# A change to a kernel

A Trainium2 kernel in Tile for eight cores. Each change is traced through the code before it is run; then its result is given, and at the end why.

## The inputs

From the reference program:

~~~python
D_MODEL = 1024
BATCH = 1
SEQ = 256
DEPTH = 2
N_A = DEPTH // 2
N_B = DEPTH - N_A
N_DENSE = (DEPTH + 1) // 2
N_MOE = DEPTH // 2
LA_HEADS = 8
LA_DK = 128
LA_DV = 128
QK_W = LA_HEADS * LA_DK
V_W = LA_HEADS * LA_DV
QKV_W = 2 * QK_W + V_W
A_PROJ_W = QKV_W + V_W + 2 * LA_HEADS
CONV_W = 4
CHUNK = 64
SW_HEADS = 16
SW_KV_HEADS = 4
SW_GROUP = SW_HEADS // SW_KV_HEADS
SW_HD = 64
Q_W = SW_HEADS * SW_HD
KV_W = SW_KV_HEADS * SW_HD
WINDOW = 128
BLOCK = 128
N_BUCKETS = 32
MAX_DIST = 128
D_FF = 3584
N_EXPERTS = 8
TOP_K = 2
EPS = 1e-6
NEG_INF = -1e30
kernel_name = "yoco_gdn_swa_sink_moe"
_drawn_inputs = setup_float32
def setup_float32(seed: int = 0) -> dict:
    key = jax.random.key(0)
    ks = iter(jax.random.split(key, 32))
    D = D_MODEL
    def nrm(shape, scale):
        return jax.random.normal(next(ks), shape, jnp.float32) * scale
    def gain(shape):
        return 1.0 + nrm(shape, 0.02)
    x = nrm((BATCH, SEQ, D), 1.0)
    a_norm = gain((N_A, D))
    a_w_in = nrm((N_A, D, A_PROJ_W), D ** -0.5)
    a_conv = nrm((N_A, CONV_W, QKV_W), CONV_W ** -0.5)
    a_log_decay = jnp.log(jax.random.uniform(next(ks), (N_A, LA_HEADS), jnp.float32, 1.0, 16.0))
    dt = jnp.exp(jax.random.uniform(next(ks), (N_A, LA_HEADS), jnp.float32,
                                    math.log(1e-3), math.log(1e-1)))
    a_dt_bias = dt + jnp.log(-jnp.expm1(-dt))
    a_out_norm = gain((N_A, LA_DV))
    a_w_out = nrm((N_A, V_W, D), V_W ** -0.5)
    kv_norm = gain((D,))
    kv_w = nrm((D, 2 * KV_W), D ** -0.5)
    k_norm = gain((SW_HD,))
    b_norm = gain((N_B, D))
    b_w_q = nrm((N_B, D, Q_W), D ** -0.5)
    q_norm = gain((N_B, SW_HD))
    b_sinks = nrm((N_B, SW_HEADS), 1.0)
    b_w_o = nrm((N_B, Q_W, D), Q_W ** -0.5)
    rel_bias = nrm((N_BUCKETS, SW_HEADS), 0.5)
    ffn_norm = gain((DEPTH, D))
    dense_w_gate = nrm((N_DENSE, D, D_FF), D ** -0.5)
    dense_w_up = nrm((N_DENSE, D, D_FF), D ** -0.5)
    dense_w_down = nrm((N_DENSE, D_FF, D), D_FF ** -0.5)
    moe_router = nrm((N_MOE, D, N_EXPERTS), D ** -0.5)
    moe_w_gate = nrm((N_MOE, N_EXPERTS, D, D_FF), D ** -0.5)
    moe_w_up = nrm((N_MOE, N_EXPERTS, D, D_FF), D ** -0.5)
    moe_w_down = nrm((N_MOE, N_EXPERTS, D_FF, D), D_FF ** -0.5)
    return {"x": x, "a_norm": a_norm, "a_w_in": a_w_in, "a_conv": a_conv,
            "a_log_decay": a_log_decay, "a_dt_bias": a_dt_bias, "a_out_norm": a_out_norm,
            "a_w_out": a_w_out, "kv_norm": kv_norm, "kv_w": kv_w, "k_norm": k_norm,
            "b_norm": b_norm, "b_w_q": b_w_q, "q_norm": q_norm, "b_sinks": b_sinks,
            "b_w_o": b_w_o, "rel_bias": rel_bias, "ffn_norm": ffn_norm,
            "dense_w_gate": dense_w_gate, "dense_w_up": dense_w_up, "dense_w_down": dense_w_down,
            "moe_router": moe_router, "moe_w_gate": moe_w_gate, "moe_w_up": moe_w_up,
            "moe_w_down": moe_w_down}
def setup_float32(seed=0):
    import zlib
    import numpy as np
    out = dict(_drawn_inputs(seed))
    spreads = {}
    factors = {'k_norm': 4.7, 'b_norm': 5.383, 'q_norm': 8.0, 'b_sinks': 22.081}
    for name, (base, spread) in spreads.items():
        noise = np.random.default_rng([zlib.crc32(name.encode()), seed]).standard_normal(out[name].shape)
        drawn = base * np.exp(spread * noise) if base else spread * noise
        out[name] = __import__('jax').numpy.asarray(drawn.astype(out[name].dtype))
    for name, factor in factors.items():
        out[name] = (out[name] * factor).astype(out[name].dtype)
    return out
def setup_inputs():
    return {k: jnp.asarray(v).astype(jnp.bfloat16) for k, v in setup_float32(0).items()}
~~~

## The kernel

This version passes the check below. Parts that the changes do not touch are left out, as marked.

~~~python
import ml_dtypes
import numpy as np
import concourse.bass as bass
from concourse import mybir
BF = mybir.dt.bfloat16
F16 = mybir.dt.float16
F32 = mybir.dt.float32
I32 = mybir.dt.int32
A = mybir.ActivationFunctionType
OP = mybir.AluOpType
AX = mybir.AxisListType
P = 128
G8 = [list(range(8))]
EPS = 1e-6
def input_shard_spec():
    a = ("core_a", "core_b", "hbm")
    return {
        "moe_w_gate": (None, a, None, None),
        "moe_w_up": (None, a, None, None),
        "moe_w_down": (None, a, None, None),
        "dense_w_gate": (None, None, a),
        "dense_w_up": (None, None, a),
# ... lines 23 to 27 left out
def _t5_bucket(dist):
    n = np.maximum(dist, 0)
    safe = np.maximum(n, 1).astype(np.float32)
    large = 16 + (np.log(safe / 16) / np.log(128 / 16) * 16).astype(np.int32)
    large = np.minimum(large, 31)
    return np.where(n < 16, n, large).astype(np.int32)
# ... lines 34 to 51 left out
def kernel(tc, ins, outs):
    nc = tc.nc
    ins = {n: h[tuple(slice(None) for _ in h.shape)] for n, h in ins.items()}
    c16_np, c32_np, oh_np, neg_np = _consts()
    c16_d = nc.inline_tensor(c16_np, name="c16tab")
    c32_d = nc.inline_tensor(c32_np, name="c32tab")
    oh_d = nc.inline_tensor(oh_np, name="ohtab")
    neg_d = nc.inline_tensor(neg_np, name="negtab")
    pid = nc.partition_id()
    from contextlib import ExitStack
    es = ExitStack()
    with es:
# ... lines 64 to 67 left out
        dr = es.enter_context(tc.tile_pool(name="dr", bufs=1, space=bass.MemoryType.DRAM))
        def ps(name, shape=(P, 512), dt=F32):
            return pp.tile(list(shape), dt, tag="ps", name=name)
        def gate_on(dma, on):
            tc.add_manual_dep(
                dma.ins, on.ins.name,
                mybir.DependencyInfo(mybir.DependencyClass.Sync, mybir.DependencyReason.DATA),
                reason="window")
# ... lines 76 to 78 left out
        def phase(name, side="right"):
            p = tc.sbuf_pool(name=name, bufs=1, reuse_waits="tile", side=side)
            pools.append(p)
            return p.__enter__()
        def end_phase():
            pools.pop().__exit__(None, None, None)
        wD = phase("dense")
        sp = phase("gdn", "left")
        x = sp.tile([P, 2, 1024], BF, name="x", tag="x")
        c16 = cp.tile([P, c16_np.shape[1]], F16, name="c16")
        c32 = cp.tile([P, c32_np.shape[1]], F32, name="c32")
        rowsA = sp.tile([8, P], BF, name="rowsA")
        rowsB = [sp.tile([5, P], BF, name=f"rowsB{j}") for j in range(3)]
        rowsC = sp.tile([34, P], BF, name="rowsC")
        bc = sp.tile([P, 4], BF, name="bc")
        rb = sp.tile([32, 2], BF, name="rb")
        win = ins["a_w_in"][0]
        wba = sp.tile([P, 8, 16], BF, name="wba")
        wqkv = sp.tile([P, 8, 3, P], BF, name="wqkv")
        wz = sp.tile([P, 8, P], BF, name="wz")
        nc.gpsimd.dma_start(out=rowsA[:], in_=ins["a_norm"][0].rearrange("(k p) -> k p", p=P))
        identb = cp.tile([P, P], BF, name="identb")
        nc.gpsimd.memset(identb[:], 0.0)
        nc.gpsimd.affine_select(out=identb[:], in_=identb[:], compare_op=OP.not_equal, fill=1.0, base=0, pattern=[[-1, P]], channel_multiplier=1)
        def cols_of(off, n):
            return win[:, bass.ds(pid * (P if n > 1 else 1) + off, n)].rearrange("(k p) f -> p k f", p=P)
        nc.sync.dma_start(out=x[:, 0, :], in_=ins["x"][0][0:P, :])
        nc.scalar.dma_start(out=x[:, 1, :], in_=ins["x"][0][P:2 * P, :])
        nc.gpsimd.dma_start(out=rowsB[2][4:5, :], in_=ins["a_out_norm"][0:1, :])
        nc.gpsimd.dma_start(out=rowsC[0:16, :], in_=ins["ffn_norm"].rearrange("l (k p) -> (l k) p", p=P))
        nc.gpsimd.dma_start(out=rowsC[16:24, :], in_=ins["kv_norm"].rearrange("(k p) -> k p", p=P))
        nc.gpsimd.dma_start(out=rowsC[24:32, :], in_=ins["b_norm"][0].rearrange("(k p) -> k p", p=P))
        nc.gpsimd.dma_start(out=rowsC[32:33, :].rearrange("o (r f) -> o r f", r=2), in_=ins["q_norm"][0:1, :].unsqueeze(1).to_broadcast([1, 2, 64]))
        nc.gpsimd.dma_start(out=rowsC[33:34, :].rearrange("o (r f) -> o r f", r=2), in_=ins["k_norm"].unsqueeze(0).unsqueeze(1).to_broadcast([1, 2, 64]))
        def conv_rows(j):
            nc.sync.dma_start(out=rowsB[j][0:4, :], in_=ins["a_conv"][0][:, bass.ds(pid * P + j * 1024, P)])
        conv_rows(1)
        nc.sync.dma_start(out=wqkv[:, :, 1, :], in_=cols_of(1024, P))
        nc.sync.dma_start(out=wba[:], in_=win[:, 4096:4112].rearrange("(k p) f -> p k f", p=P))
        nc.sync.dma_start(out=bc[:, 0:1], in_=ins["a_log_decay"][0:1, bass.ds(pid, 1)].partition_broadcast(P))
        nc.sync.dma_start(out=bc[:, 1:2], in_=ins["a_dt_bias"][0:1, bass.ds(pid, 1)].partition_broadcast(P))
        nc.sync.dma_start(out=wqkv[:, :, 0, :], in_=cols_of(0, P))
        conv_rows(0)
# ... lines 122 to 126 left out
        xo = sp.tile([32, 1024], BF, name="xo")
        nc.sync.dma_start(out=xo[:], in_=ins["x"][0][bass.ds(pid * 32, 32), :])
        wout = sp.tile([P, 1024], BF, name="wout")
        nc.sync.dma_start(out=wout[:], in_=ins["a_w_out"][0])
        dgu = wD.tile([P, 8, 2, 448], BF, name="dgu")
        nc.sync.dma_start(out=dgu[:, :, 0, :], in_=ins["dense_w_gate"][0].rearrange("(k p) f -> p k f", p=P))
        nc.sync.dma_start(out=dgu[:, :, 1, :], in_=ins["dense_w_up"][0].rearrange("(k p) f -> p k f", p=P))
        ddn = wD.tile([P, 4, 1024], BF, name="ddn")
        nc.sync.dma_start(out=ddn[:, 0:3, :], in_=ins["dense_w_down"][0][0:384, :].rearrange("(k p) f -> p k f", p=P))
        nc.sync.dma_start(out=ddn[0:64, 3, :], in_=ins["dense_w_down"][0][384:448, :])
        nc.gpsimd.memset(ddn[64:128, 3, :], 0.0)
        wmix = wD.tile([P, 8, P], BF, name="wmix")
        wq = sp.tile([P, 8, P], BF, name="wq")
        nc.sync.dma_start(out=wq[:], in_=ins["b_w_q"][0].rearrange("(k p) f -> p k f", p=P))
        oh = sp.tile([32, 383], F16, name="oh")
        nc.sync.dma_start(out=oh[:], in_=oh_d[:, :])
        neg = sp.tile([1, 383], BF, name="neg")
        nc.sync.dma_start(out=neg[:], in_=neg_d[0:1, :])
        wkk = sp.tile([P, 8, 64], BF, name="wkk")
        wv = sp.tile([P, 8, 64], BF, name="wv")
        pid2 = pid // 2
        kvw = ins["kv_w"]
        nc.sync.dma_start(out=wkk[:], in_=kvw[:, bass.ds(pid2 * 64, 64)].rearrange("(k p) f -> p k f", p=P))
        nc.sync.dma_start(out=wv[:], in_=kvw[:, bass.ds(pid2 * 64 + 256, 64)].rearrange("(k p) f -> p k f", p=P))
        wo = wA.tile([P, 1024], BF, name="wo", tag="wo")
        nc.sync.dma_start(out=wo[:], in_=ins["b_w_o"][0])
        wr = wA.tile([P, 8, 8], BF, name="wr")
        nc.sync.dma_start(out=wr[:], in_=ins["moe_router"][0].rearrange("(k p) e -> p k e", p=P))
        gu_dmas, gu = [], []
        dn_dmas = []
        def load_gu(i, on=None, js=(0, 1), ks=(0, 8)):
            if len(gu) == i:
                gu.append(gp.tile([P, 2, 8, 256], BF, tag="gu", name=f"gu{i}"))
            for j in js:
                d = nc.sync.dma_start(
                    out=gu[i][:, j, ks[0]:ks[1]],
                    in_=ins[("moe_w_gate", "moe_w_up")[j]][0, 0][ks[0] * P:ks[1] * P, i * 256:(i + 1) * 256].rearrange("(k p) f -> p k f", p=P))
                if on is not None:
                    gate_on(d, on)
        dn_pieces = [(q, f + a, n) for q in range(4) for f in range(0, 28, 7) for a, n in ((0, 4), (4, 3))]
        def load_dn(on, n):
            for _ in range(n):
                q, f, m = dn_pieces.pop(0)
                d = nc.sync.dma_start(
                    out=dn[q][:, f:f + m, :],
                    in_=ins["moe_w_down"][0, 0][f * P:(f + m) * P, q * 256:(q + 1) * 256].rearrange("(k p) f -> p k f", p=P))
                if on is not None:
                    gate_on(d, on)
        pieces = [(i, j, k) for i in range(11) for j in range(2) for k in (0, 4)]
        def nxt(on, n):
            for _ in range(n):
                if pieces:
                    i, j, k = pieces.pop(0)
                    load_gu(i, on, (j,), (k, k + 4))
                else:
                    load_dn(on, 1)
        nxt(None, 7)
        ident = c16[:, 0:128]
        trile32 = c32[:, 0:128]
        trist16 = cp.tile([P, P], F16, name="trist16")
        iota = cp.tile([P, 256], F16, name="iota")
        blkb = cp.tile([P, P], BF, name="blkb")
        antib = cp.tile([P, P], BF, name="antib")
        onesb = cp.tile([P, P], BF, name="onesb")
        nc.vector.memset(onesb[:], 1.0)
        onesw = cp.tile([P, 512], BF, name="onesw")
        nc.vector.memset(onesw[:], 1.0)
        ones16 = cp.tile([P, P], F16, name="ones16")
        nc.vector.memset(ones16[:], 1.0)
        epsc = cp.tile([P, 1], F32, name="epsc")
        nc.vector.memset(epsc[:], EPS)
        onec = cp.tile([P, 1], F32, name="onec")
        nc.vector.memset(onec[:], 1.0)
        lnsc = cp.tile([P, 1], F32, name="lnsc")
        nc.vector.memset(lnsc[:], float(np.log(P ** -0.5)))
        nc.scalar.copy(c16[:, 0:P], identb[:])
        id32 = cp.tile([P, P], F32, name="id32")
        nc.scalar.copy(id32[:], identb[:])
        def bcast(ap, shape):
            return ap.to_broadcast(shape)
        cols = cp.tile([P, 64], F32, name="cols")
        def gain_cols(rt, n, parts):
            prow = ps("prow", (P, 64), BF)
            nc.tensor.transpose(prow[:, 0:n], rt[0:n, :], identb[0:n, 0:n])
            for d, s0, m in parts:
                nc.vector.tensor_copy(cols[:, d:d + m], prow[:, s0:s0 + m])
        def warm(n, at=3, on=None):
            for i in range(n):
                pw = ps("pwarm")
                mm = nc.tensor.matmul(pw[:], onesb[:], onesw[:], start=True, stop=True)
                if i == at and on is not None:
                    on(mm)
        ss = sp.tile([P, 2], F32, name="ss")
        rs = sp.tile([P, 2], F32, name="rs")
        xs = sp.tile([P, 2, 1024], F16, name="xs", tag="xs")
        xnT = sp.tile([P, 8, 256], F16, name="xnT")
        ss2 = sp.tile([P, 2], F32, name="ss2")
        xq = sp.tile([P, 512], BF, name="xq")
        warm(4)
        nc.scalar.activation(xs[:, 0, 0:512], x[:, 0, 0:512], A.Square, accum_out=ss[:, 0:1])
        nc.vector.scalar_tensor_tensor(xq[:], x[:, 0, 512:1024], 1.0, x[:, 0, 512:1024], op0=OP.mult, op1=OP.mult,
                                       accum_out=ss2[:, 0:1])
        pts = []
        for T in range(2):
            for k2 in range(4):
                if T == 0:
                    pts.append(ps("pt", (P, 512), BF))
                for kk in range(2):
                    k = k2 * 2 + kk
                    nc.tensor.transpose(pts[k2][:, kk * 256 + T * 128:kk * 256 + T * 128 + 128],
                                        x[:, T, k * 128:(k + 1) * 128], identb[:])
            if T == 0:
                gain_cols(rowsA, 8, [(0, 0, 8)])
        nc.vector.tensor_scalar(ss[:, 0:1], ss[:, 0:1], ss2[:, 0:1], None, op0=OP.add)
        nc.scalar.activation(xs[:, 1, :], x[:, 1, :], A.Square, accum_out=ss[:, 1:2])
        def xev(k):
            src = pts[k // 2][:, k % 2 * 256:k % 2 * 256 + 256]
            if k in (5, 7):
                nc.scalar.activation(xnT[:, k, :], src, A.Copy, scale=cols[:, k:k + 1])
            else:
                nc.vector.tensor_scalar(xnT[:, k, :], src, cols[:, k:k + 1], None, op0=OP.mult)
# ... lines 248 to 255 left out
        qkvp = sp.tile([P, 3, 260], F16, name="qkvp")
        nc.gpsimd.memset(qkvp[:, :, 0:4], 0.0)
        dcw = sp.tile([P, 3, 4, P], F16, name="dcw")
        def mkdcw(j):
            nc.gpsimd.tensor_tensor(dcw[:, j], bcast(ident.unsqueeze(1), [P, 4, P]),
                                    bcast(cols[:, 40 + 4 * j:44 + 4 * j].unsqueeze(2), [P, 4, P]), op=OP.mult)
        pjs = {}
        def proj(j, ks=(0, 1, 2, 3, 4, 5, 7, 6)):
            if j not in pjs:
                pjs[j] = ps("pj", (P, 256))
            for k in ks:
                nc.tensor.matmul(pjs[j][:], wqkv[:, k, j, :], xnT[:, k, :], start=(k == 0), stop=(k == 6))
        mkdcw(1)
        proj(1, (0, 1, 2, 5, 3))
        prs = ps("prs", (P, 256))
        for T in range(2):
            nc.tensor.matmul(prs[:, T * 128:(T + 1) * 128], bcast(rs[:, T:T + 1], [P, P]), id32[:], start=True, stop=True)
        proj(1, (4, 7, 6))
        pba = ps("pba", (P, 2, 2, 8))
        for T in range(2):
            for k in range(8):
                nc.tensor.matmul(pba[:, T].rearrange("p f j -> p (f j)"), xnT[:, k, T * 128:(T + 1) * 128], wba[:, k, :],
                                 start=(k == 0), stop=(k == 7))
        rsB = sp.tile([P, 256], F32, name="rsB")
        nc.scalar.copy(rsB[:], prs[:])
        def conv_in(j):
            nc.vector.tensor_tensor(qkvp[:, j, 4:260], pjs[j][:], rsB[:], op=OP.mult)
        conv_in(1)
        gain_cols(rowsB[0], 4, [(40, 0, 4)])
        mkdcw(0)
        nc.gpsimd.dma_start(out=bc[:, 2:4], in_=ins["b_sinks"][0:1, bass.ds(pid * 2, 2)].partition_broadcast(P))
        nc.gpsimd.dma_start(out=rb[:], in_=ins["rel_bias"][:, bass.ds(pid * 2, 2)])
        scal = cp.tile([P, 8], F32, name="scal")
        nc.vector.tensor_copy(scal[:, 0:2], bc[:, 0:2])
        nc.scalar.activation(scal[:, 4:5], scal[:, 0:1], A.Exp)
        ba = sp.tile([P, 2, 2], F32, name="ba")
        nc.vector.tensor_tensor(ba[:], pba[:, :, :, bass.ds(pid, 1)].rearrange("p t f j -> p f (t j)"), bcast(rs[:].unsqueeze(1), [P, 2, 2]), op=OP.mult)
        u = sp.tile([P, 2], F32, name="u")
        nc.vector.tensor_scalar(u[:], ba[:, 1, :], scal[:, 1:2], None, op0=OP.add)
        ua = sp.tile([P, 2], F32, name="ua")
        nc.scalar.activation(ua[:], u[:], A.Abs)
        nc.scalar.activation(ua[:], ua[:], A.Exp, scale=-1.0)
        nc.scalar.activation(ua[:], ua[:], A.Ln, bias=onec[:])
        beta = sp.tile([P, 2], F32, name="beta")
        nc.vector.tensor_scalar(beta[:], ba[:, 0, :], -60.0, None, op0=OP.max)
        nc.scalar.activation(beta[:], beta[:], A.Exp, scale=-1.0)
        g = sp.tile([P, 2], F32, name="g")
        pcs, esl = {}, {}
        def conv_mm(j):
            pcs[j] = ps("pc", (P, 256))
            for t in range(4):
                nc.tensor.matmul(pcs[j][:], dcw[:, j, t, :], qkvp[:, j, 1 + t:257 + t], start=(t == 0), stop=(t == 3))
        def sil_max(j):
            esl[j] = sp.tile([P, 256], F32, name=f"esil{j}")
            nc.vector.tensor_scalar(esl[j][:], pcs[j][:], -40.0, None, op0=OP.max)
        def sil_act(j, i):
            e = esl[j]
            if i == 1 and j == 1:
                nc.vector.tensor_scalar(e[:], e[:], 1.0, None, op0=OP.add)
            elif i == 1:
                nc.scalar.activation(e[:], e[:], A.Ln, bias=onec[:])
            elif i == 2 and j == 1:
                nc.vector.reciprocal(e[:], e[:])
            else:
                nc.scalar.activation(e[:], e[:], A.Exp, scale=-1.0)
        def sil_mul(j, out):
            nc.vector.tensor_tensor(out, pcs[j][:], esl[j][:], op=OP.mult)
        qkvs = sp.tile([P, 2, 256], F16, name="qkvs")
        v16 = sp.tile([P, 256], F16, name="v16")
        sqb = sp.tile([P, 2, 256], BF, name="sqb")
        rqk = sp.tile([P, 256], F32, name="rqk")
        rqh = sp.tile([P, 2, 256], F16, name="rqh")
        qkn = sp.tile([P, 2, 256], F16, name="qkn")
        qT = qkn[:, 0, :]
        kT = qkn[:, 1, :]
        pssd = {}
        def l2_sq(j):
            nc.vector.tensor_tensor(sqb[:, j, :], qkvs[:, j, :], qkvs[:, j, :], op=OP.mult)
        def l2_mm(j):
            pssd[j] = ps("pss", (P, 256))
            nc.tensor.matmul(pssd[j][:], onesb[:], sqb[:, j, :], start=True, stop=True)
        def l2_act(j, i):
            if i == 0:
                nc.scalar.activation(rqk[:], pssd[j][:], A.Ln, bias=epsc[:])
            else:
                nc.scalar.activation(rqh[:, j, :], rqk[:], A.Exp, scale=-0.5, **({} if j else {"bias": lnsc[:]}))
        def l2_mul(j):
            nc.vector.tensor_tensor(qkn[:, j, :], qkvs[:, j, :], rqh[:, j, :], op=OP.mult)
        conv_mm(1)
        sil_max(1)
        for i in range(3):
            sil_act(1, i)
        nc.vector.scalar_tensor_tensor(u[:], u[:], 0.0, ua[:], op0=OP.max, op1=OP.add)
        nc.vector.tensor_scalar(g[:], u[:], scal[:, 4:5], -1.0, op0=OP.mult, op1=OP.mult)
        nc.vector.tensor_scalar(beta[:], beta[:], 1.0, None, op0=OP.add)
        nc.vector.reciprocal(beta[:], beta[:])
        proj(0)
        pG = ps("pG", (P, 256))
        pGc = ps("pGc", (P, 2))
        nc.tensor.matmul(pGc[:], trile32, g[:], start=True, stop=True)
        for c in range(2):
            nc.tensor.matmul(pG[:, c * 128:(c + 1) * 128], bcast(g[:, c:c + 1], [P, P]), trile32, start=True, stop=True)
        conv_in(0)
        Gc = sp.tile([P, 3], F32, name="Gc")
        nc.vector.tensor_copy(Gc[:, 0:2], pGc[:])
        conv_mm(0)
        sil_mul(1, qkvs[:, 1, :])
        l2_sq(1)
        l2_mm(1)
        D = sp.tile([P, 3, P], F32, name="D")
        def mkD(i, c):
            nc.vector.tensor_scalar(D[:, i, :], pG[:, c * 128:(c + 1) * 128], Gc[:, i:i + 1], 0.0, op0=OP.subtract, op1=OP.min)
        mkD(0, 0)
        mkD(1, 1)
        nc.scalar.activation(D[:, 0:2, :], D[:, 0:2, :], A.Exp)
        pB = ps("pB", (P, 256))
        for c in range(2):
            nc.tensor.matmul(pB[:, c * 128:(c + 1) * 128], bcast(beta[:, c:c + 1], [P, P]), id32[:], start=True, stop=True)
        l2_act(1, 0)
        l2_act(1, 1)
# ... lines 376 to 382 left out
        DB = sp.tile([P, 3, P], F32, name="DB", tag="xs")
        l2_mul(1)
        nc.vector.tensor_tensor(DB[:, 0:2, :], D[:, 0:2, :], pB[:].rearrange("p (a b) -> p a b", a=2), op=OP.mult)
        AT = sp.tile([P, 3, P], F16, name="AT")
        BT = sp.tile([P, 2, 4, P], F16, name="BT", tag="x")
# ... lines 388 to 404 left out
        HV = ((0, 4), (4, 8))
        blk = [None]
        def send(j, d, src_, **kw):
            cc, sems = blk[0][1:3]
            inc = cc.remote_dma_broadcast_einops(d, src_, remote_sem=sems[j], **kw)
            cc.wait_inc(sems[j], inc, acquire=[d])
        def close():
            blk[0][0].close()
            blk[0] = None
        def open_block(nm, more, cuts=HV):
            src = [(cp if i < 2 else wA).tile([P, 8, b - a, 32], F16, tag=("xsrc0", "xsrc1", "wvf")[i], name=f"xsrc{i}") for i, (a, b) in enumerate(cuts)]
            dst = [cp.tile([P, 8, (b - a) * 32], F16, tag=("xdst0", "xdst1", "TB")[i], name=f"xdst{i}_" + nm) for i, (a, b) in enumerate(cuts)]
            st = ExitStack()
            cc = st.enter_context(tc.collective(replica_groups=G8, shared_outs=[d[:] for d in dst] + more, sems=len(cuts) + len(more)))
            blk[0] = (st, cc, cc.sems, src, dst)
            return src, dst
        def gather_tiles(nm):
            al = [cp.tile([P, 8, 4, 32], F16, tag=f"hnA{i}", name=f"hnA{i}_{nm}") for i in range(2)]
            return al, [t[:].rearrange("p r k t -> p r (k t)") for t in al]
        alf = gather_tiles("f")
        open_block("a", alf[1])
        XX = {}
        def put(key, src, eng):
            t = sp.tile([P, P], F16, name="xx_" + "".join(map(str, key)), bufs=2)
            if eng == "a":
                nc.scalar.copy(t[:], src)
            else:
                nc.vector.tensor_copy(t[:], src)
            XX[key] = t
        for c in range(2):
            py = ps("py", (P, 128))
            nc.tensor.matmul(py[:], ident, ident, start=True, stop=False)
            nc.tensor.matmul(py[:], BT[:, c, 0, :], ident, start=False, stop=True)
            z = sp.tile([P, P], F16, name=f"xx_{c}1", bufs=2)
            nc.vector.tensor_tensor(z[:], ident, BT[:, c, 0, :], op=OP.add)
            XX[c, 1] = z
            put((c, 0), py[:], "a")
        def merge(l, f1, f2, f3, last=False):
# ... lines 443 to 451 left out
                py = ps("py", (P, 128))
# ... lines 453 to 461 left out
            for c in range(2):
# ... lines 463 to 467 left out
                if not last:
                    put((c, 0), px[:], "a")
                put((c, 1), pz[:], "a" if last and c == 1 else "v")
            for f in f3:
                f()
        keep = {}
        zt = sp.tile([P, 256], F32, name="zt")
        def v_tr():
            keep["ptk"] = ps("ptk", (P, 256), F16)
            for c in range(2):
                nc.tensor.transpose(keep["ptk"][:, c * 128:(c + 1) * 128], v16[:, c * 128:(c + 1) * 128], ident)
        vb = sp.tile([P, 2, P], F16, name="vb")
        def v_b(c):
            nc.scalar.activation(vb[:, c, :], keep["ptk"][:, c * 128:c * 128 + 128], A.Copy, scale=beta[:, c:c + 1])
        def at2():
            nc.vector.tensor_tensor(DB[:, 2, :], D[:, 2, :], pB[:, 128:256], op=OP.mult)
            nc.vector.tensor_tensor(AT[:, 2, :], pK[:, 256:384], DB[:, 2, :], op=OP.mult)
        def q_mm():
            keep["pQ"] = ps("pQ", (P, 384))
            for i, (a_, b_) in enumerate(((0, 0), (1, 1), (0, 1))):
                nc.tensor.matmul(keep["pQ"][:, i * 128:(i + 1) * 128], kT[:, a_ * 128:(a_ + 1) * 128],
                                 qT[:, b_ * 128:(b_ + 1) * 128], start=True, stop=True)
        aT = sp.tile([P, 3, P], F16, name="aT")
        def q_ev():
            nc.vector.tensor_tensor(aT[:], keep["pQ"][:].rearrange("p (a b) -> p a b", a=3), D[:], op=OP.mult)
        ez = sp.tile([P, 256], F32, name="ez")
        def z_in():
            nc.vector.tensor_tensor(zt[:], pzz[:], rsB[:], op=OP.mult)
        def z_max():
            nc.vector.tensor_scalar(ez[:], zt[:], -40.0, None, op0=OP.max)
        def z_mul():
            nc.vector.scalar_tensor_tensor(zt[:], zt[:], cols[:, 52:53], ez[:], op0=OP.mult, op1=OP.mult)
        def z_act(i):
            if i == 1:
                nc.scalar.activation(ez[:], ez[:], A.Ln, bias=onec[:])
            else:
                nc.scalar.activation(ez[:], ez[:], A.Exp, scale=-1.0)
        F = lambda f, *a_: (lambda: f(*a_))
# ... lines 506 to 510 left out
        wqf = wA.tile([P, 8, P], F16, name="wqf", tag="wqf")
        nc.gpsimd.tensor_tensor(wqf[:], wq[:], bcast(cols[:, 32:40].unsqueeze(2), [P, 8, P]), op=OP.mult)
        wkf = wA.tile([P, 8, P], F16, name="wkf", tag="wkf")
        for h in range(2):
            nc.gpsimd.tensor_tensor(wkf[:, :, h * 64:h * 64 + 64], wkk[:], bcast(cols[:, 24:32].unsqueeze(2), [P, 8, 64]), op=OP.mult)
        wvf = wA.tile([P, 8, 64], F16, name="wvf", tag="wvf")
        nc.gpsimd.tensor_tensor(wvf[:], wv[:], bcast(cols[:, 24:32].unsqueeze(2), [P, 8, 64]), op=OP.mult)
        gq = cp.tile([P, 1], F32, name="gq")
        nc.vector.tensor_scalar(gq[:], cols[:, 53:54], 0.125, None, op0=OP.mult)
        wr32 = cp.tile([P, 8, 8], F32, name="wr32")
        nc.gpsimd.tensor_tensor(wr32[:], wr[:], bcast(cols[:, 16:24].unsqueeze(2), [P, 8, 8]), op=OP.mult)
        merge(2, [F(l2_mm, 0), F(sil_act, 2, 1), z_max], [F(l2_act, 0, 0), F(sil_act, 2, 2)],
              [F(nc.vector.tensor_copy, scal[:, 2:4], bc[:, 2:4]), F(sil_mul, 2, v16[:]), F(l2_act, 0, 1), F(z_act, 0)])
        merge(3, [v_tr, F(v_b, 0), F(l2_mul, 0)], [F(v_b, 1), q_mm, F(z_act, 1)], [q_ev, F(z_act, 2)], True)
        vn = sp.tile([P, 2, P], F16, name="vn")
# ... lines 526 to 530 left out
        oT = sp.tile([P, 256], F16, name="oT")
        osq = sp.tile([P, 256], BF, name="osq")
        orr = ez
        r1 = sp.tile([P, P], F16, name="r1")
# ... lines 535 to 540 left out
        def o_sq(c):
            nc.scalar.activation(osq[:, c * 128:c * 128 + 128], pos[c][:], A.Square)
        def o_mm(c):
            pns.append(ps("pn", (P, 128)))
            nc.tensor.matmul(pns[c][:], onesb[:], osq[:, c * 128:c * 128 + 128], start=True, stop=True)
        def o_rs(c):
            r = orr[:, c * 128:c * 128 + 128]
            nc.scalar.activation(r, pns[c][:], A.Ln, bias=epsc[:], scale=1.0 / 128)
            nc.scalar.activation(r, r, A.Exp, scale=-0.5)
        def o_z(c):
            nc.vector.tensor_tensor(zt[:, c * 128:c * 128 + 128], pos[c][:], zt[:, c * 128:c * 128 + 128], op=OP.mult)
        def o_out(c):
            nc.vector.tensor_tensor(oT[:, c * 128:c * 128 + 128], zt[:, c * 128:c * 128 + 128], orr[:, c * 128:c * 128 + 128], op=OP.mult)
# ... lines 554 to 563 left out
        hT = cp.tile([P, 8, 32], F32, name="hT")
        TB = cp.tile([P, 2, 256], BF, name="TB")
# ... lines 566 to 571 left out
        o_rs(1)
        warm(2)
        o_out(1)
        fb = cp.tile([2, 383], BF, name="fb")
        def bias_rows():
            pb = ps("pb", (2, 383))
            nc.tensor.matmul(pb[:], rb[:], oh[:], start=True, stop=False)
            nc.tensor.matmul(pb[:], onesb[0:1, 0:2], neg[:], start=False, stop=True)
            nc.scalar.copy(fb[:], pb[:])
        def bias_bounce():
            dbs = dr.tile([2, 383], BF, name="db")
            nc.sync.dma_start(out=dbs[:], in_=fb[:])
            for h in range(2):
                row = dbs[h, :]
                skew = bass.AP(tensor=row.tensor, offset=row.offset, ap=[[1, P], [1, 256]])
                nc.sync.dma_start(out=TB[:, h, :], in_=skew)
        def late_consts():
            nc.gpsimd.affine_select(out=trist16[:], in_=ones16[:], compare_op=OP.is_gt, fill=0.0, base=0, pattern=[[1, P]], channel_multiplier=-1)
            nc.gpsimd.memset(antib[:], 0.0)
            nc.gpsimd.affine_select(out=antib[:], in_=antib[:], compare_op=OP.not_equal, fill=1.0, base=1 - P, pattern=[[1, P]], channel_multiplier=1)
            nc.gpsimd.memset(blkb[:], 0.0)
            for b in (0, 64):
                nc.gpsimd.memset(blkb[b:b + 64, b:b + 64], 1.0)
            pio = ps("pio", (P, P))
            nc.tensor.matmul(pio[:], ones16[:], trist16[:], start=True, stop=True)
            for b in range(2):
                nc.vector.tensor_scalar(iota[:, b * 128:b * 128 + 128], pio[:], 128.0 * b, None, op0=OP.add)
        def exchange_sum(parts, nm, more, mid=None, on_ev=None, on_ev0=None, cuts=HV, fin=None):
            src, dst = blk[0][3:] if blk[0] is not None else open_block(nm, more, cuts)
            sqo = cp.tile([P, 8, 32], BF, name="sqo")
            def sum_mm(i):
                a, b = cuts[i]
                pe = ps("pe", (P, (b - a) * 32))
                for r in range(8):
                    nc.tensor.matmul(pe[:], ident, dst[i][:, r, :], start=(r == 0), stop=(r == 7))
                return pe[:].rearrange("p (k t) -> p k t", t=32)
            for i, (a, b) in enumerate(cuts):
# ... lines 609 to 617 left out
                send(i, dst[i][:], src[i][:].rearrange("p s k t -> p s (k t)"), rearrange="R p S f -> S p R f")
                if i == 0 and on_ev0 is not None:
                    on_ev0(ev)
            if on_ev is not None:
# ... lines 622 to 627 left out
            for i, (a, b) in enumerate(cuts):
                pev = sum_mm(i)
                nc.vector.tensor_tensor(hT[:, a:b, :], hT[:, a:b, :], pev, op=OP.add)
                nc.vector.tensor_tensor(sqo[:, a:b, :], hT[:, a:b, :], hT[:, a:b, :], op=OP.mult)
            return sqo
        def rstd_own(sq):
            pq = ps("pq", (P, 32))
            for k in range(8):
                nc.tensor.matmul(pq[:], onesb[:], sq[:, k, :], start=(k == 0), stop=(k == 7))
            r = cp.tile([P, 32], F32, name="rso")
            nc.scalar.activation(r[:], pq[:], A.Ln, bias=epsc[:], scale=1.0 / 1024)
            nc.scalar.activation(r[:], r[:], A.Exp, scale=-0.5)
            return r
        def norm_gather(al, base, r, nm, nwarm, on):
            hl = [cp.tile([P, 4, 32], F16, tag=f"hl{i}", name=f"hl{i}_{nm}") for i in range(2)]
            for i in range(2):
                mm = nc.vector.tensor_tensor(hl[i][:], base[:, 4 * i:4 * i + 4, :], bcast(r[:].unsqueeze(1), [P, 4, 32]), op=OP.mult)
                send(2 + i, al[1][i], hl[i][:].rearrange("p k t -> p (k t)"), repeat="R p f -> S p R f")
            close()
            on(mm)
            warm(nwarm)
            return lambda k: al[0][k // 4][:, :, k % 4, :]
        def silu_mul(out, pg, pu, nm):
            nc.scalar.activation(out, pg, A.Silu)
            return nc.vector.tensor_tensor(out, out, pu, op=OP.mult)
        def parts1(k):
            p = ps("pw", (P, 256))
            nc.tensor.matmul(p[:], wout[:, k * 128:(k + 1) * 128], oT[:], start=True, stop=True)
            return p[:]
        sq = exchange_sum(parts1, "a", alf[1], lambda: (bias_rows(), nc.scalar.preload_act_table_set("natural_log_exp_and_others"), warm(2)), lambda m: nxt(m, 5))
        end_phase()
        dp = phase("dn", "left")
        dnp = pools.pop()
        dn = [dp.tile([P, 28, 256], BF, name=f"dn{q}") for q in range(4)]
        sp = phase("ffn")
        r = rstd_own(sq)
        hg = cp.tile([P, 8, 32], F32, name="hg")
        nc.gpsimd.tensor_tensor(hg[:], hT[:], bcast(cols[:, 8:16].unsqueeze(2), [P, 8, 32]), op=OP.mult)
        hnA = norm_gather(alf, hg, r, "f", 3, lambda m: (bias_bounce(), late_consts(), nxt(m, 8)))
        actT = sp.tile([P, 4, 256], F16, name="actT")
        nc.gpsimd.memset(actT[64:128, 3, :], 0.0)
        pgus = [None] * 4
        def up_mm(f, k0, k1):
            if k0 == 0:
                pgus[f] = [ps("pgu", (P, 256)) for j in range(2 if f < 3 else 1)]
            for j in range(2 if f < 3 else 1):
                for k in range(k0, k1):
                    w = dgu[:, k, j, f * 128:(f + 1) * 128] if f < 3 else wmix[:, k, :]
                    mm = nc.tensor.matmul(pgus[f][j][:], w, hnA(k), start=(k == 0), stop=(k == 7))
                    if f == 3 and k == 0:
                        nxt(mm, 4)
        up_mm(0, 0, 4)
        up_mm(1, 0, 4)
        for f in range(4):
# ... lines 682 to 686 left out
            sg = sp.tile([P, 256], F32, name="sg", bufs=2)
# ... lines 688 to 694 left out
        def dmm(k, f):
            nc.tensor.matmul(pds[k][:], ddn[:, f, k * 128:(k + 1) * 128], actT[:, f, :], start=(f == 0), stop=(f == 3))
        def parts2(k):
            if k == 0:
                for kk in range(2):
                    pds[kk] = ps("pd", (P, 256))
                    for f in range(3):
                        dmm(kk, f)
            elif k > 1:
                pds[k] = ps("pd", (P, 256))
                for f in range(3):
                    dmm(k, f)
            dmm(k, 3)
            return pds[k][:]
        alr = gather_tiles("r")
        sq = exchange_sum(parts2, "b", alr[1], lambda: (nc.scalar.preload_act_table_set("natural_log_exp_and_others"), warm(3)),
                          lambda m: nxt(m, 4), lambda m: nxt(m, 2))
        end_phase()
        end_phase()
        sp = phase("att")
        r = rstd_own(sq)
        hrA = norm_gather(alr, hT, r, "r", 6, lambda m: nxt(m, 2))
        qk = sp.tile([P, 2, 256], F16, name="qk")
        sq2 = sp.tile([P, 2, 256], BF, name="sq2")
        rn = sp.tile([P, 2, 256], F32, name="rn")
        pqk = {1: ps("pqk", (P, 256)), 0: ps("pqk", (P, 256))}
        for k0 in (0, 4):
            for j, w in ((1, wkf), (0, wqf)):
                for k in range(k0, k0 + 4):
                    mm = nc.tensor.matmul(pqk[j][:], w[:, k, :], hrA(k), start=(k == 0), stop=(k == 7))
                    if j == 1 and k == 0:
                        nxt(mm, 13)
                if k0:
                    nc.scalar.activation(sq2[:, j, :], pqk[j][:], A.Square)
        pvv = ps("pvv", (64, 256))
        vt = sp.tile([P, 2, 64], F16, name="vt")
        def v_mm(k0, k1):
            for k in range(k0, k1):
                nc.tensor.matmul(pvv[:], wvf[:, k, :], hrA(k), start=(k == 0), stop=(k == 7))
        for j in (1, 0):
            pn = ps("pn", (P, 256))
            nc.tensor.matmul(pn[:], blkb[:], sq2[:, j, :], start=True, stop=True)
            v_mm(*((0, 2) if j else (2, 8)))
            nc.scalar.activation(rn[:, j, :], pn[:], A.Ln, bias=epsc[:], scale=1.0 / 64)
            nc.scalar.activation(rn[:, j, :], rn[:, j, :], A.Exp, scale=-0.5)
            nc.vector.scalar_tensor_tensor(qk[:, j, :], pqk[j][:], cols[:, 54:55] if j else gq[:], rn[:, j, :],
                                           op0=OP.mult, op1=OP.mult)
        vT = sp.tile([64, 256], F16, name="vT")
        nc.scalar.copy(vT[:], pvv[:])
        HN = [(h, n) for h in range(2) for n in (1, 0)]
        mx = sp.tile([P, 2, 2], F32, name="mx")
        nm = sp.tile([P, 2, 2], F32, name="nm")
        den = sp.tile([P, 2, 2], F32, name="den")
        es_ = sp.tile([P, 2, 2], F32, name="es_")
        pr_ = sp.tile([P, 2, 384], F16, name="pr_")
        PT = sp.tile([P, 2, 384], F16, name="PT")
        pS = {}
        for h, n in HN:
            pS[h, n] = ps("pS", (P, 256 if n else 128))
            nc.tensor.matmul(pS[h, n][:], antib[:], TB[:, h, :] if n else TB[:, h, 128:256], start=True, stop=False)
        for h, n in HN:
            hs = slice(h * 64, (h + 1) * 64)
            nc.tensor.matmul(pS[h, n][:], qk[hs, 0, 128 * n:128 * n + 128], qk[hs, 1, 0:128 + 128 * n], start=False, stop=True)
        pvt = ps("pvt", (P, 128), F16)
        for T in range(2):
            nc.tensor.transpose(pvt[:, T * 64:(T + 1) * 64], vT[:, T * 128:(T + 1) * 128], ident[0:64, 0:64])
        nc.scalar.copy(vt[:], pvt[:].rearrange("p (a b) -> p a b", a=2))
        for h, n in HN:
            p_ = pS[h, n]
            nc.vector.reduce_max(mx[:, h, n:n + 1], p_[:], axis=AX.X)
            nc.vector.tensor_scalar(nm[:, h, n:n + 1], mx[:, h, n:n + 1], scal[:, 2 + h:3 + h], -1.0, op0=OP.max, op1=OP.mult)
            if n == 0:
                nc.scalar.activation(es_[:, h, :], nm[:, h, :], A.Exp, bias=scal[:, 2 + h:3 + h])
            nc.scalar.activation(pr_[:, h, 0:256] if n else pr_[:, h, 256:384], p_[:], A.Exp, bias=nm[:, h, n:n + 1],
                                 accum_out=den[:, h, n:n + 1])
        rd = sp.tile([P, 2, 2], F16, name="rd")
        prb = ps("prb", (P, 256))
        rB = sp.tile([P, 256], F32, name="rB")
        pO = ps("pO", (P, 256))
        OT = sp.tile([P, 256], F16, name="OT")
        def p_tr(h):
            pa, pb_ = ps("pT", (P, 256)), ps("pT", (P, 128))
            for j in range(3):
                nc.tensor.matmul(pa[:, j * 128:(j + 1) * 128] if j < 2 else pb_[:], pr_[:, h, j * 128:(j + 1) * 128], ident,
                                 start=True, stop=True)
            if h == 0:
                nc.vector.tensor_copy(PT[:, h, 0:256], pa[:])
            else:
                nc.scalar.copy(PT[:, h, 0:256], pa[:])
            nc.vector.tensor_copy(PT[:, h, 256:384], pb_[:])
        def o_den(h):
            nc.vector.tensor_tensor(den[:, h, :], den[:, h, :], es_[:, h, :], op=OP.add)
            nc.vector.reciprocal(den[:, h, :], den[:, h, :])
            nc.vector.tensor_copy(rd[:, h, :], den[:, h, :])
        def o_bc(h):
            for n in range(2):
                nc.tensor.matmul(prb[h * 64:h * 64 + 64, n * 128:n * 128 + 128], bcast(rd[:, h, n:n + 1], [P, 64]), ident,
                                 start=True, stop=True)
        p_tr(0)
        o_den(0)
        o_den(1)
        p_tr(1)
        o_bc(0)
        o_bc(1)
        nc.scalar.copy(rB[:], prb[:])
        for h in range(2):
            hs = slice(h * 64, (h + 1) * 64)
            nc.tensor.matmul(pO[hs, 0:128], vt[:, 0, :], PT[:, h, 256:384], start=True, stop=True)
            nc.tensor.matmul(pO[hs, 128:256], vt[:, 0, :], PT[:, h, 0:128], start=True, stop=False)
            nc.tensor.matmul(pO[hs, 128:256], vt[:, 1, :], PT[:, h, 128:256], start=False, stop=True)
        nc.vector.tensor_tensor(OT[:], pO[:], rB[:], op=OP.mult)
        def parts3(k):
            p = ps("pw3", (P, 256))
            nc.tensor.matmul(p[:], wo[:, k * 128:(k + 1) * 128], OT[:], start=True, stop=True)
            return p[:]
        X = cp.tile([P, 2, 1024], F16, name="X", tag="X")
        GX = cp.tile([P, 2, 8], F16, name="GX", tag="GX")
        sqr = exchange_sum(parts3, "c", [GX[:], X[:]], lambda: warm(2), lambda m: nxt(m, 7))
        end_phase()
        sp = phase("moe")
        hg2 = cp.tile([P, 8, 32], F32, name="hg")
        nc.gpsimd.tensor_tensor(hg2[:], hT[:], bcast(cols[:, 16:24].unsqueeze(2), [P, 8, 32]), op=OP.mult)
        plg = ps("plg", (32, 8))
        for k in range(4):
            nc.tensor.matmul(plg[:], hT[:, k, :], wr32[:, k, :], start=(k == 0), stop=False)
        pq = ps("pq", (P, 32))
        pqc = ps("pqc", (32, 1))
        for k in range(8):
            nc.tensor.matmul(pq[:], onesb[:], sqr[:, k, :], start=(k == 0), stop=(k == 7))
        for k in range(8):
            nc.tensor.matmul(pqc[:], sqr[:, k, :], onesb[:, 0:1], start=(k == 0), stop=(k == 7))
        for k in range(4, 8):
            nc.tensor.matmul(plg[:], hT[:, k, :], wr32[:, k, :], start=False, stop=(k == 7))
        r = sp.tile([P, 32], F32, name="rmo")
        rc = sp.tile([32, 1], F32, name="rmc")
        nc.scalar.activation(r[:], pq[:], A.Ln, bias=epsc[:], scale=1.0 / 1024)
        nc.scalar.activation(r[:], r[:], A.Exp, scale=-0.5)
        nc.scalar.activation(rc[:], pqc[:], A.Ln, bias=epsc[0:32, :], scale=1.0 / 1024)
        nc.scalar.activation(rc[:], rc[:], A.Exp, scale=-0.5)
        hm = sp.tile([P, 8, 32], F16, name="hm")
        nc.vector.tensor_tensor(hm[:], hg2[:], bcast(r[:].unsqueeze(1), [P, 8, 32]), op=OP.mult)
        lg = sp.tile([32, 8], F32, name="lg")
        nc.vector.tensor_scalar(lg[:], plg[:], rc[:], None, op0=OP.mult)
        top = sp.tile([32, 8], F32, name="top")
        nc.vector.max(top[:], lg[:])
        gt = sp.tile([32, 8], F32, name="gt")
        ntop = sp.tile([32, 4], F32, name="ntop")
        xtok = sp.tile([32, 1024], F16, name="xtok")
        gtk = sp.tile([32, 8], F16, name="gtk")
        pxts = []
        for hh in range(2):
            pxt = ps("pxt", (32, 512), F16)
            pxts.append(pxt)
            for k in range(4):
                nc.tensor.transpose(pxt[:, k * 128:(k + 1) * 128], hm[:, hh * 4 + k, :], ident)
        nc.vector.tensor_scalar(ntop[:, 0:1], top[:, 0:1], -1.0, None, op0=OP.mult)
        nc.scalar.activation(gt[:], lg[:], A.Exp, bias=ntop[:, 0:1])
        nc.vector.tensor_copy(xtok[:, 0:512], pxts[0][:])
        nc.vector.scalar_tensor_tensor(gtk[:], lg[:], top[:, 1:2], gt[:], op0=OP.is_ge, op1=OP.mult)
        ev = nc.scalar.copy(xtok[:, 512:1024], pxts[1][:])
        nxt(ev, 8)
        nc.scalar.preload_act_table_set("silu_and_others")
        for i, (d_, s_) in enumerate(((GX[:], gtk[:]), (X[:], xtok[:]))):
            send(2 + i, d_, s_, repeat="R (T t) c -> S (R t) T c", sizes={"T": 2, "t": 16})
        close()
        YTs = [cp.tile([P, 4, 256], F16, name=f"YT{i}", tag=f"hnA{i}") for i in range(2)]
        YT = lambda d: YTs[d // 4][:, d % 4, :]
        for t in YTs:
            nc.gpsimd.memset(t[:], 0.0)
        warm(5)
        smb = []
        for i in range(3):
            smb.append(sp.tile([P, 2, 256], F16, name=f"smb{i}"))
            nc.gpsimd.memset(smb[-1][:], 0.0)
        m16 = sp.tile([P, 2], F16, name="m16")
        gcol = GX[:, :, bass.ds(pid, 1)].rearrange("p a b -> p (a b)")
        nc.vector.tensor_scalar(m16[:], gcol, 0.0, None, op0=OP.is_gt)
        m32 = sp.tile([P, 2], F32, name="m32")
        nc.vector.tensor_scalar(m32[:], gcol, 0.0, None, op0=OP.is_gt)
        ppos = ps("ppos", (P, 4))
        nc.tensor.matmul(ppos[:, 0:1], trist16[:], m16[:, 0:1], start=True, stop=True)
        nc.tensor.matmul(ppos[:, 1:2], trist16[:], m16[:, 1:2], start=True, stop=False)
        nc.tensor.matmul(ppos[:, 1:2], ones16[:], m16[:, 0:1], start=False, stop=True)
        nc.tensor.matmul(ppos[:, 2:3], ones16[:], m16[:, 0:1], start=True, stop=False)
        mm = nc.tensor.matmul(ppos[:, 2:3], ones16[:], m16[:, 1:2], start=False, stop=True)
        warm(2)
        cnt = sp.tile([1, 2], I32, name="cnt")
        nc.vector.tensor_scalar(cnt[:, 0:1], ppos[0:1, 2:3], 1.0, None, op0=OP.max)
        pos = sp.tile([P, 2], F32, name="pos")
        nc.vector.tensor_copy(pos[:], ppos[:, 0:2])
        Sel = wA.tile([P, 2, 256], BF, name="Sel", tag="wkf")
        for T in range(2):
            nc.vector.tensor_scalar(Sel[:, T, :], iota[:], pos[:, T:T + 1], m32[:, T:T + 1], op0=OP.is_equal, op1=OP.mult)
        shp = {}
        for en, eng in (("pe", nc.tensor), ("act", nc.scalar), ("dve", nc.vector)):
            n = eng.value_load(cnt[0:1, 0:1], min_val=1, max_val=256)
            sr = eng.shape_register(0)
# ... lines 892 to 896 left out
        XgT = sp.tile([P, 8, 256], BF, name="XgT")
# ... lines 898 to 905 left out
        wide = sp.tile([1, 1], F32, name="wide")
        nc.vector.tensor_scalar(wide[:], ppos[0:1, 2:3], 128.0, 256.0, op0=OP.is_gt, op1=OP.mult)
        nc.vector.tensor_scalar(cnt[:, 1:2], wide[:], 1.0, None, op0=OP.max)
        g16 = sp.tile([P, 2], F16, name="g16")
        gsum = sp.tile([P, 2], F32, name="gsum")
        nc.vector.reduce_sum(gsum[:], GX[:], axis=AX.X)
        nc.vector.reciprocal(gsum[:], gsum[:])
        nc.vector.tensor_tensor(g16[:], gsum[:], gcol, op=OP.mult)
        SGT = wA.tile([P, 2, 256], BF, name="SGT", tag="wqf")
        aM = sp.tile([P, 28, 256], BF, name="aM")
# ... lines 916 to 941 left out
        gsl = sp.tile([P, 2], F32, name="gsl")
# ... lines 943 to 949 left out
        pys = {}
        def down(ds, f0=0, f1=28):
            for d in ds:
                if f0 == 0:
                    pys[d] = ps("py_", (P, 256))
            for f in range(f0, f1):
                for d in ds:
                    nc.tensor.matmul(Dp(pys[d][:]), dn[d // 2][:, f, (d % 2) * 128:(d % 2 + 1) * 128], Dp(aM[:, f, :]),
                                     start=(f == 0), stop=(f == 27))
            if f1 == 28:
                for d in ds:
                    if d == 7:
                        nc.vector.tensor_copy(Dv(YT(d)), Dv(pys[d][:]))
                    else:
                        nc.scalar.activation(Da(YT(d)), Da(pys[d][:]), A.Copy)
        def tr(d):
            pyt = ps("pyt", (P, 256), F16)
            for s in range(2):
                nc.tensor.transpose(pyt[:, s * 128:(s + 1) * 128], YT(d)[:, s * 128:(s + 1) * 128], ident)
            Yt[d] = sp.tile([P, 256], F16, name="Yt", bufs=3)
            if d % 2:
                for s in range(2):
                    nc.scalar.activation(Yt[d][:, s * 128:(s + 1) * 128], pyt[:, s * 128:(s + 1) * 128], A.Copy, scale=gsl[:, s:s + 1])
            else:
                nc.vector.tensor_tensor(Yt[d][:].rearrange("p (s c) -> p s c", s=2), pyt[:].rearrange("p (s c) -> p s c", s=2),
                                        bcast(gsl[:].unsqueeze(2), [P, 2, 128]), op=OP.mult)
        def comb(d):
            p = ps("pf", (P, 256))
            nc.tensor.matmul(p[:], Yt[d][:, 0:128], SGT[:, 0, :], start=True, stop=False)
            nc.tensor.matmul(D2(p[:]), Yt[d][:, 128:256], D2(SGT[:, 1, :]), start=False, stop=True)
            return p[:]
        def parts4(d):
            if d == 0:
                down((0,))
                down((1,))
                tr(0)
            if d < 4:
                down((d + 2,))
                tr(d + 1)
            elif d == 4:
                down((6, 7), 0, 21)
                tr(5)
            return comb(d)
        hb = sp.tile([P, 8, 32], BF, name="hb")
        cuts = ((0, 4), (4, 6), (6, 8))
        ocuts = ((0, 6), (6, 8))
        obs = [sp.tile([32, (b - a) * P], BF, name=f"ob{a}") for a, b in ocuts]
        OAs = [cp.tile([P, 2, (b - a) * P], BF, name=f"OA{a}", tag="hg" if a else "X") for a, b in ocuts]
        def add_hb(i, pev):
            a, b = cuts[i]
            vw = lambda ap: ap.rearrange("p k (t T) -> p k T t", T=2)
            nc.vector.tensor_tensor(hb[:, a:b, :].rearrange("p k (T t) -> p k T t", T=2), vw(hT[:, a:b, :]), vw(pev), op=OP.add)
        def out_tr(i):
            a, b = cuts[i]
            if i == 2:
                for k, cp_ in ((6, nc.vector.tensor_copy), (7, nc.scalar.copy)):
                    pfo = ps("pfo", (32, P), BF)
                    nc.tensor.transpose(pfo[:], hb[:, k, :], identb[:])
                    cp_(obs[1][:, (k - 6) * P:(k - 5) * P], pfo[:])
                return
            pfo = ps("pfo", (32, (b - a) * P), BF)
            for k in range(a, b):
                nc.tensor.transpose(pfo[:, (k - a) * 128:(k - a + 1) * 128], hb[:, k, :], identb[:])
            (nc.vector.tensor_copy if i == 1 else nc.scalar.copy)(obs[i // 2][:, (a % 6) * P:(a % 6 + b - a) * P], pfo[:])
        def out_send(i):
            send(3 + i, OAs[i][:], obs[i][:], repeat="R (T t) c -> S (R t) T c", sizes={"T": 2, "t": 16})
# ... lines 1016 to 1038 left out
~~~

## The check

Each version is built for the chip and then run in the instruction-level simulator with its race detector on. The run must end, and the outputs must be finite and agree with the reference within bounds. A version can fail by a data race, a semaphore race, a deadlock, NaN or inf, wrong values, a read of memory that it has not written, or a refusal by the build. The simulator fills memory that was never written with NaN and refuses most reads of bytes that still belong to an earlier tile. Tile gives a tile its slot at its first write; tiles of one tag take their slots in the order in which the code first writes them, while other ready work may be reordered; a deadlock over slots is found when the kernel is built. The race detector takes semaphore waits and drains, with what follows from them, as order. Queue order serves between TensorE's matmuls and transposes, except in the row-tile case below; on another engine it does not order a compute instruction's write after an earlier compute instruction's read, whatever the distance. It also counts as data races, when nothing orders them, two engines on one PSUM bank and 32-partition quadrant, reads included; two matmuls from different row tiles of one tiling mode into one bank and quadrant; and two Pool instructions in which different Q7 cores both read or both write the same 16 partitions, the cores being counted from each operand's start partition. A wait on an engine's compute instruction covers its earlier compute instructions. Most reads of SBUF or PSUM bytes last written under another tensor's name are refused, padding included.

## Change 1, to the kernel above

~~~diff
--- before.py
+++ after.py
@@ -283,8 +283,6 @@
         conv_in(1)
         gain_cols(rowsB[0], 4, [(40, 0, 4)])
         mkdcw(0)
-        nc.gpsimd.dma_start(out=bc[:, 2:4], in_=ins["b_sinks"][0:1, bass.ds(pid * 2, 2)].partition_broadcast(P))
-        nc.gpsimd.dma_start(out=rb[:], in_=ins["rel_bias"][:, bass.ds(pid * 2, 2)])
         scal = cp.tile([P, 8], F32, name="scal")
         nc.vector.tensor_copy(scal[:, 0:2], bc[:, 0:2])
         nc.scalar.activation(scal[:, 4:5], scal[:, 0:1], A.Exp)
@@ -311,11 +309,11 @@
         def sil_act(j, i):
             e = esl[j]
             if i == 1 and j == 1:
-                nc.vector.tensor_scalar(e[:], e[:], 1.0, None, op0=OP.add)
+                nc.gpsimd.tensor_scalar(e[:], e[:], 1.0, -1.0, op0=OP.add, op1=OP.pow)
             elif i == 1:
                 nc.scalar.activation(e[:], e[:], A.Ln, bias=onec[:])
             elif i == 2 and j == 1:
-                nc.vector.reciprocal(e[:], e[:])
+                pass
             else:
                 nc.scalar.activation(e[:], e[:], A.Exp, scale=-1.0)
         def sil_mul(j, out):
@@ -345,6 +343,8 @@
         sil_max(1)
         for i in range(3):
             sil_act(1, i)
+        nc.gpsimd.dma_start(out=bc[:, 2:4], in_=ins["b_sinks"][0:1, bass.ds(pid * 2, 2)].partition_broadcast(P))
+        nc.gpsimd.dma_start(out=rb[:], in_=ins["rel_bias"][:, bass.ds(pid * 2, 2)])
         nc.vector.scalar_tensor_tensor(u[:], u[:], 0.0, ua[:], op0=OP.max, op1=OP.add)
         nc.vector.tensor_scalar(g[:], u[:], scal[:, 4:5], -1.0, op0=OP.mult, op1=OP.mult)
         nc.vector.tensor_scalar(beta[:], beta[:], 1.0, None, op0=OP.add)
~~~

### Trace

1. The diff, hunk by hunk.
   - Hunk 1 removes two Pool-queue DMAs, into `bc[:, 2:4]` and `rb[:]`, that stood after `mkdcw(0)`.
   - Hunk 2, in `sil_act`: for j = 1, i = 1 the VectorE add of 1.0 becomes a Pool `tensor_scalar` with `op0=OP.add, op1=OP.pow` and scalars 1.0 and -1.0, in place on `e` = `esl[1]`, an SBUF tile [128, 256] F32. For j = 1, i = 2 the VectorE reciprocal becomes `pass`.
   - Hunk 3 puts the same two DMAs after the loop `for i in range(3): sil_act(1, i)`.
   - No pool, tag, shape or PSUM tile changes.

2. The moved DMAs. The destinations are `bc = sp.tile([P, 4], BF, name="bc")` and `rb = sp.tile([32, 2], BF, name="rb")`. Is any reader now ahead of the write in code order? `bc[:, 2:4]` is read by `F(nc.vector.tensor_copy, scal[:, 2:4], bc[:, 2:4])` in `merge(2, ...)`, far below. `rb` is read in `bias_rows`, called from the first `exchange_sum`. None reads columns 2:4 or `rb`. Both writes still precede their reads, so Tile records the read-after-write edges.

3. Slot timing of the moved writes. Tile gives a slot at first write, so the first write of `rb` moves later. Does that meet a shared tag? `rb` has its own name as tag, one tile, in pool `sp` of phase "gdn"; `bc` was first written earlier by the sync DMAs into columns 0 and 1. No other tile of the gdn pool waits on either slot, and `end_phase()` for gdn comes after `bias_rows`. The question of a cycle closes there.

4. The new Pool operation: operand memory. `esl[j] = sp.tile([P, 256], F32, ...)` is SBUF. PSUM is read only in `sil_max`, by `nc.vector.tensor_scalar(esl[j][:], pcs[j][:], -40.0, ...)`, and in `sil_mul`, both VectorE. So the rule that GpSimd cannot touch PSUM is not met. Two immediates fill both scalar positions, and both operators are given.

5. Is `OP.pow` legal on Pool? The printed code uses add, mult, max, min, subtract, is_equal, is_gt and is_ge, never pow. The Trainium skill does not say which ALU operators Pool takes; it describes a C++ loop on the Q7 cores for elementwise work, which excludes nothing by structure. This remains the open risk: a refusal is possible, but no printed line supports one.

6. Values. By hand for j = 1: i = 0 takes the else branch, e = exp(-max(pc, -40)). i = 1 gives (e + 1) ** -1. i = 2 does nothing. The removed pair gave 1 / (1 + e). Operand order is tensor op scalar: `op0=OP.subtract, op1=OP.min` in `mkD` computes pG - Gc, so pow means (e + 1) to the power -1. Range: e is at most exp(40) = 2.35e17, so e + 1 lies in [1, 2.4e17] and its inverse in about [4.2e-18, 1]; the base is positive and finite, so no NaN from a negative or zero base. Rounding stays in F32, and the product goes to F16 `qkvs[:, 1, :]`.

7. Does the i = 2 branch affect other j? `elif i == 2 and j == 1: pass` is specific to 1. For j = 0 and 2, i = 1 is Ln with `onec` and i = 2 is exp(-ln(1 + e)). These are untouched.

8. Ordering of the new write. The chain on `e` is VectorE max, ScalarE Exp, Pool pow, VectorE `sil_mul(1, qkvs[:, 1, :])`. Each neighbour crosses engines, and Tile makes every semaphore from the access history. Pool to Pool: previous instructions are `mkdcw(0)` writing `dcw[:, 0]`, before it `mkdcw(1)` writing `dcw[:, 1]`, and the memset of `qkvp`; next are DMAs to `bc` and `rb`. Does a Q7 core share partitions wrongly? `e` starts at partition 0 and spans 128 for both input and output, so core k keeps its 16 partitions; in-place elementwise reads its own element before writing it. `dcw` and `e` are separate tiles.

9. Pool and VectorE contention. The skill's SBUF page describes the shared port as an exclusive lock that blocks, which costs time, not correctness. The SWDGE DMAs now queue behind the pow, which waits for ScalarE's Exp; that Exp depends on `conv_mm(1)`, fed by `mkdcw(1)`, emitted before. Nothing in that chain reads `bc[:, 2:4]` or `rb`, so no cycle forms. The later gpsimd `wqf` work comes after in code too.

10. Forecast. No ordering, space or initialisation fault appears. The riskiest new access is the Pool in-place write of `esl[1]`, closed by the tracked reads in `sil_mul`, with `sil_max` writing the tile first. The residual doubt is acceptance of pow on Pool. A pass is expected, with a build refusal the next likeliest result.

Verdict before the run: it passes the check (chance of passing: 83 in 100).

### Result

The version was refused by the build.

~~~text
AssertionError: tensor_scalar on nc.gpsimd: op0=add and op1=pow must each be one of bypass, add, subtract, mult, max, min, is_equal, is_gt, is_ge, is_le, is_lt, the Pool engine's TENSOR_SCALAR op set (neuron-cc: NCC_IXCG966 "Instruction engine check failed (Pool)"; a bit-vector op pair is a Vector-engine-only form there, NCC_IBIR766). not_equal and the bit-vector ops run on nc.vector.tensor_scalar; divide, pow, mod and abs_max on neither engine's tensor_scalar
~~~

## Trying a fix

The message refuses `nc.gpsimd.tensor_scalar` because `op1=pow` is outside the Pool engine's TENSOR_SCALAR op set; `op0=add` is inside it. Step 5 of the trace raised this risk but left it open. The line is in `sil_act`, on the branch i = 1 and j = 1, reached by `sil_act(1, i)` after `sil_max(1)`. It folds `e + 1` and the inverse into one operation, and `pass` at i = 2 relies on that inverse. The message rules `pow` and `divide` out of `tensor_scalar` on both Pool and VectorE, so another engine or a divide there would not help. A repair has to leave an accepted operator on Pool and supply the inverse outside this `tensor_scalar`. The add can stay on Pool, and the `nc.vector.reciprocal` that the change removed can return. The moved DMAs are not at fault.

~~~diff
--- before.py
+++ after.py
@@ -310,9 +310,9 @@
             e = esl[j]
             if i == 1 and j == 1:
-                nc.gpsimd.tensor_scalar(e[:], e[:], 1.0, -1.0, op0=OP.add, op1=OP.pow)
+                nc.gpsimd.tensor_scalar(e[:], e[:], 1.0, None, op0=OP.add)
             elif i == 1:
                 nc.scalar.activation(e[:], e[:], A.Ln, bias=onec[:])
             elif i == 2 and j == 1:
-                pass
+                nc.vector.reciprocal(e[:], e[:])
             else:
                 nc.scalar.activation(e[:], e[:], A.Exp, scale=-1.0)
~~~

The Pool operation now uses only `add`, which the message lists, and `e` is again 1 / (1 + exp) before `sil_mul`. Tile orders ScalarE Exp, Pool add, VectorE reciprocal and the product through their accesses to `esl[1]`, an SBUF tile starting at partition 0. No slot or space total changes. The moved DMAs, untested behind the refusal, still precede their readers in code. The remaining risk is a second fault that the build refusal hid. Chance of passing: 92 in 100.

The patched version passed the check.

The pass confirms that the build takes the add on Pool, and that the reciprocal on VectorE and the two moved DMAs hold in the same run; no run tested the DMA moves alone, and the patched version was not run on a chip. The patch cures the fault for the check. It gives up the inverse on Pool, so one of the two operations returns to VectorE. The text before the patch says that a repair has to leave an operator on Pool; only the aim of the change asks for that, since the kernel before the change passes with both operations on VectorE. No other printed line uses `pow`.

## Why change 1 failed

The deciding rule is that both operators of a `tensor_scalar` must be in the set that the issuing engine's instruction accepts; one accepted operator does not carry the other. The rule comes from the build's message. Before the change these lines kept to it: the add stood alone in its `tensor_scalar` with `None` as the second scalar, and the inverse was a separate `nc.vector.reciprocal(e[:], e[:])`, which needs no ALU operator from that set.

On a chip. The build refuses this version, so no program exists and nothing reaches a chip.

The trace in hindsight. Step 5 found the right place and asked the right question, "Is `OP.pow` legal on Pool?", noted that the printed code uses no pow, and left the risk open. Its list of the operators in the printed code is not complete: it leaves out `not_equal`, which `affine_select` takes as `compare_op`.

What went wrong is the weight. "a C++ loop on the Q7 cores for elementwise work, which excludes nothing by structure" took programmable cores as evidence that an instruction accepts any operator. Step 10 then expected a pass with the refusal only next likeliest, and the verdict put the pass at 83 in 100.

The printed code could not list the accepted operators, but it gave a hint: the passing kernel forms the same inverse as an add followed by a reciprocal, and for the other j uses Ln and Exp. Knowledge of the engine's operator set would have settled it before the run.

Steps 2 and 3 hold on the moved DMAs, and the patched version, which keeps them in their new place, passed. The arithmetic in step 6 is right, but the instruction is never built.

To carry over. When a change fuses operations into one `tensor_scalar` or moves it to Pool, check both ALU operators against the set that the engine's instruction accepts; pow is accepted there by neither Pool nor VectorE, as the message states.
